# A change to a kernel

A Trainium2 kernel in raw Bass. Each change is traced through the code before it is run; then its result is given, and at the end why.

## The inputs

From the reference program:

~~~python
D_MODEL = 1024
BATCH = 1
SEQ = 256
DEPTH = 1
HEAD_DIM = 64
MOBA_HEADS = 8
NSA_HEADS = 8
NSA_GROUPS = 2
NSA_HPG = NSA_HEADS // NSA_GROUPS
N_HEADS_TOTAL = MOBA_HEADS + NSA_HEADS
MOBA_WIDTH = MOBA_HEADS * HEAD_DIM
NSA_WIDTH = NSA_HEADS * HEAD_DIM
NSA_KV_WIDTH = NSA_GROUPS * HEAD_DIM
MOBA_BLOCK = 256
MOBA_TOPK = 3
CMP_LEN = 32
CMP_STRIDE = 16
CMP_HIDDEN = 256
SEL_BLOCK = 64
SEL_TOPN = 16
WINDOW = 512
NUM_BUCKETS = 32
MAX_DISTANCE = 1024
Q_CHUNK = 64
EPS = 1e-6
NEG = -1e30
BIG = 1e30
SPLIT_SIZES = (MOBA_WIDTH, MOBA_WIDTH, MOBA_WIDTH, MOBA_WIDTH, NSA_WIDTH, NSA_KV_WIDTH, NSA_KV_WIDTH, NSA_KV_WIDTH, NSA_KV_WIDTH, NSA_KV_WIDTH, NSA_KV_WIDTH, 3 * NSA_HEADS, NSA_WIDTH, 2 * D_MODEL)
IN_WIDTH = sum(SPLIT_SIZES)
DEPTH_2 = 2
GRID_W = 64
CTX_LEN = 256
N_Q_HEADS = 8
N_KV_HEADS = 2
ATTN_WIDTH = N_Q_HEADS * HEAD_DIM
KV_WIDTH = 2 * N_KV_HEADS * HEAD_DIM
CONV_CH = D_MODEL - ATTN_WIDTH
CONF_K = 31
ROPE_AXIS_DIM = HEAD_DIM // 2
Q_BLOCK = 128
def setup_inputs(seed=0):
    out = dict(first_inputs(seed))
    for name, value in second_inputs(seed + 1).items():
        if name != "x":
            out[name + "_2"] = value
    for name, value in third_inputs(seed + 2).items():
        if name != "x":
            out[name + "_3"] = value
    return out
def setup_inputs(seed=0):
    import zlib
    import numpy as np
    out = dict(_drawn_inputs(seed))
    spreads = {}
    factors = {'q_norm_a': 2.928,
     'k_norm_a': 3.3,
     'q_norm_b': 4.051,
     'k_norm_cmp': 5.12,
     'k_norm_sel': 4.935,
     'k_norm_win': 4.574,
     'cmp_pos_k': 5.923,
     'cmp_pos_v': 2.68,
     'ev_q_g_2': 8.0,
     'ev_k_g_2': 8.0,
     'ev_ln_b_2': 4.265,
     'mem_norm_3': 8.0,
     'gla_gate_b_3': 3.329,
     'gla_out_norm_3': 13.427,
     'mem_qk_norm_3': 8.0,
     'conv_b_3': 2.91}
    for name, (base, spread) in spreads.items():
        noise = np.random.default_rng([zlib.crc32(name.encode()), seed]).standard_normal(out[name].shape)
        drawn = base * np.exp(spread * noise) if base else spread * noise
        out[name] = jnp.asarray(drawn.astype(out[name].dtype))
    for name, factor in factors.items():
        out[name] = (out[name] * factor).astype(out[name].dtype)
    return out
~~~

## The kernel

This version passes the check below. Parts that the changes do not touch are left out, as marked.

~~~python
from contextlib import ExitStack
import itertools
import math
import numpy as np
import concourse.bass as bass
from concourse import mybir
F32 = mybir.dt.float32
ALU = mybir.AluOpType
ACT = mybir.ActivationFunctionType
AX = mybir.AxisListType
D = 1024
S = 256
# ... lines 13 to 130 left out
    def signals(self, *names):
        self.n += 1
        for name in names:
            assert name not in self.at, name
            self.at[name] = self.n
        return self.sem, 1
# ... lines 137 to 217 left out
def program(nc, A, out, planned):
# ... lines 219 to 228 left out
    with ctx:
# ... lines 230 to 252 left out
        bank = [ctx.enter_context(nc.psum_tensor(f"bank{b}", [P, 512], F32)) for b in range(8)]
# ... lines 254 to 275 left out
        pe_s, act_s, dve_s, pool_s, sp_s = (Steps(sem(f"{e}_steps"), planned.get(e)) for e in ("pe", "act", "dve", "pool", "sp"))
# ... lines 277 to 289 left out
        def waits(eng, *marks):
            for steps, name in marks:
                eng.wait_ge(*steps.after(name))
        freed = {}
        def claim(*banks):
            for b in banks:
                for steps, name in freed.pop(b, ()):
                    nc.tensor.wait_ge(*steps.after(name))
        def lend(b, *marks):
            freed[b] = marks
# ... lines 300 to 319 left out
        def root_row_pe(tag, b):
            t_ = nc.tensor
            claim(b)
            waits(t_, (pool_s, f"{tag}.rstd"))
            for t in range(2):
                ins = t_.matmul(bank[b][:, P * t:P * t + P], stats[:, 4 + t:5 + t].to_broadcast([P, P]), ident, start=True, stop=True, skip_group_check=True)
# ... lines 326 to 331 left out
        def raw_pairs_pe(tag, j, b, before):
            t_ = nc.tensor
            claim(b)
# ... lines 335 to 358 left out
        def raw_turn_pe(tag, i, b, tiles, before, by):
            claim(b)
# ... lines 361 to 420 left out
        def rstd_pool(tag, a, b, c, width, by=dve_s, tile="", also=()):
# ... lines 422 to 425 left out
            half = constant("minus_half", b.shape[0]).to_broadcast(list(b.shape))
            g.tensor_tensor(c, b, half, ALU.pow).then_inc(*pool_s.signals(f"{tag}.rstd{tile}", *also))
# ... lines 428 to 437 left out
        def turn_rooted_pe(tag, items, norm):
            waits(nc.tensor, *rooted(norm))
            for i, (src, _, _, _) in enumerate(items):
                p, b = i // 2, turn_bank(tag, i // 2)
                if i % 2 == 0:
                    claim(b)
                for t in range(2):
                    at = 256 * (i % 2) + P * t
                    ins = nc.tensor.matmul(bank[b][:, at:at + P], src(t), roots[t], start=True, stop=True, skip_group_check=True)
# ... lines 447 to 452 left out
        def turn_pe(tag, items, before=(), tokens=P, tiles=2):
            waits(nc.tensor, *before)
            for i, (src, dst, _, _) in enumerate(items):
                p, b = i // 2, turn_bank(tag, i // 2)
                if i % 2 == 0:
                    claim(b)
# ... lines 459 to 465 left out
        def turn_evac(tag, items, parity, before=(), tokens=P, tiles=2):
# ... lines 467 to 502 left out
        def twice_dve(tag, src, dst, heads, before=()):
# ... lines 504 to 515 left out
        def dense_pe(name, lhsT, chunk=None, by=(act_s, dve_s), before=(), c0=0, n=None, last=True, late=(), late_k=None, beside=None):
# ... lines 517 to 523 left out
            for t in range(2):
                b = acc_banks(name) + t
                claim(b)
# ... lines 527 to 534 left out
        def dense_T_pe(name, rhs, blocks, by=(dve_s, dve_s), before=(), order=range(8), each=None):
# ... lines 536 to 539 left out
            for t in range(2):
                b = acc_banks(name) + t
                claim(b)
                for j in range(2 * t, min(2 * t + 2, blocks)):
                    for k in order:
                        if each and j == 0:
                            waits(t_, each(k))
                        ins = t_.matmul(bank[b][:, 256 * (j % 2):256 * (j % 2) + 256], w[:, k, P * j:P * j + P], rhs[:, k, :],
                                        start=(k == order[0]), stop=(k == order[-1]), skip_group_check=True)
                ins.then_inc(*pe_s.signals(f"{name}.acc{t}", *([f"used {name}"] if t else [])))
                lend(b, (by[t], f"{name}.free{t}"))
        def copy_acc(name, dst, tiles, before=(), scale=None):
# ... lines 552 to 563 left out
        def score_bank(i, scores):
            return bank[scores[i % len(scores)]]
# ... lines 566 to 574 left out
        def attention_pe(tag, units, before=(), also=None, scores=THREE):
            t_ = nc.tensor
            waits(t_, *before)
            claim(0, 1, 2, 3, 4, 5, 6, 7)
            ahead = len(scores)
            def score(i):
                u = units[i]
                t_.matmul(score_bank(i, scores)[:, 0:u["keys"]], u["q"], u["k"], start=True, stop=True)\
# ... lines 583 to 620 left out
            for b in scores:
# ... lines 622 to 624 left out
        def attention_act(tag, units, before=(), also=None, scores=THREE):
            a = nc.scalar
            waits(a, *before)
            for i in range(len(units) + 3):
# ... lines 629 to 637 left out
                if i < len(units):
# ... lines 639 to 643 left out
                    src = biased(i, n) if u["bias"] is not None else score_bank(i, scores)[:, 0:n]
# ... lines 645 to 654 left out
        def attention_dve(tag, units, before=(), also=None, scores=THREE):
# ... lines 656 to 659 left out
            for i in range(len(units) + 3):
# ... lines 661 to 663 left out
                if i < len(units):
# ... lines 665 to 667 left out
                    if u["bias"] is not None:
                        if i >= 3:
                            v.wait_ge(*act_s.after(f"{tag}.p{i - 3}"))
                        v.tensor_tensor_reduce(out=biased(i, n), in0=score_bank(i, scores)[:, 0:n], in1=u["bias"], scale=1.0,
                                               scalar=3e38, op0=ALU.add, op1=ALU.min, accum_out=row_min[:, i:i + 1])\
                            .then_inc(*dve_s.signals(f"{tag}.s{i}"))
                    else:
                        v.tensor_reduce(row_min[:, i:i + 1], score_bank(i, scores)[:, 0:n], AX.X, ALU.min)\
                            .then_inc(*dve_s.signals(f"{tag}.s{i}"))
                if 1 <= i <= len(units) and units[i - 1]["valid"] is not None:
                    j, u = i - 1, units[i - 1]
                    v.wait_ge(*act_s.after(f"{tag}.p{j}"))
                    pj = exponentials(j, u["keys"])
                    v.tensor_tensor(pj, pj, u["valid"], ALU.mult).then_inc(*dve_s.signals(f"{tag}.v{j}"))
                if 2 <= i < len(units) + 2:
                    j, u = i - 2, units[i - 2]
                    v.wait_ge(*act_s.after(f"{tag}.p{j}"))
                    if tag in OUT_BY_ACT and j >= 4:
                        v.wait_ge(*act_s.after(f"{tag}.o{j - 4}"))
                    v.reciprocal(one_over(j), row_sum[:, j:j + 1]).then_inc(*dve_s.signals(f"{tag}.r{j}"))
                if i >= 3 and tag not in OUT_BY_ACT:
                    j, u = i - 3, units[i - 3]
                    f = one_over(j) if u["factor"] is None else weight(j)
                    v.wait_ge(*dve_s.after(f"{tag}.r{j}" if u["factor"] is None else f"{tag}.f{j}"))
                    if u["add"]:
                        v.wait_ge(*dve_s.after(f"{tag}.o{j - 1}" if tag == "diff" else f"{tag}.o{j - 2}"))
                    v.wait_ge(*pe_s.after(f"{tag}.pv{j}"))
                    src = bank[j % 2][:, 0:u["dst"].shape[-1]]
                    if u["add"]:
                        v.scalar_tensor_tensor(out=u["dst"], in0=src, scalar=f, in1=u["dst"], op0=ALU.mult, op1=ALU.add)\
                            .then_inc(*dve_s.signals(f"{tag}.o{j}"))
                    else:
                        v.tensor_scalar(u["dst"], src, f, None, ALU.mult).then_inc(*dve_s.signals(f"{tag}.o{j}"))
                if also:
                    also(i)
# ... lines 703 to 709 stand in the diff
                    for i in (2 * s, 2 * s + 1):
                        if i >= ahead:
                            t_.wait_ge(*act_s.after(f"{tag}.p{i - ahead}"))
                    for i in (2 * s, 2 * s + 1):
                        t_.matmul(score_bank(i, scores)[:, 0:units[i]["keys"]], units[i]["q"], units[i]["k"], start=True, stop=True)\
                            .then_inc(*pe_s.signals(f"{tag}.qk{i}"))
                if 1 <= s <= n:
                    for m in range(2):
                        j = 2 * s - 2 + m
                        t_.wait_ge(*dve_s.after(f"{tag}.n{j}"))
                        if j >= 2:
                            t_.wait_ge(*act_s.after(f"{tag}.pt{j - 2}"))
                        p = exponentials(j, units[j]["keys"])
                        for k in range(units[j]["keys"] // P):
                            ins = t_.transpose(bank[6 + m][:, P * k:P * k + P], p[:, P * k:P * k + P], ident)
                        ins.then_inc(*pe_s.signals(f"{tag}.T{j}"))
                if s >= 2:
                    g = s - 2
                    for m in range(2):
                        t_.wait_ge(*act_s.after(f"{tag}.pt{2 * g + m}"))
                    if g >= 2:
                        t_.wait_ge(*act_s.after(f"{tag}.o{g - 2}"))
                    kt = len(units[2 * g]["v"])
                    for k, m in itertools.product(range(kt), range(2)):
                        ins = t_.matmul(bank[g % 2][HD * m:HD * m + HD, 0:P], units[2 * g + m]["v"][k], pT_buf[:, m, P * k:P * k + P],
                                        start=(k == 0), stop=(k == kt - 1), skip_group_check=True)
                    ins.then_inc(*pe_s.signals(f"{tag}.pv{g}"))
                if also:
                    also(s)
            for g in (n - 2, n - 1):
                lend(g % 2, (act_s, f"{tag}.o{g}"))
            for b in scores:
# ... lines 742 to 744 left out
        def paired_act(tag, units, outs, before=(), also=None, scores=THREE):
# ... lines 746 to 748 left out
            for s in range(n + 2):
                if s < n:
                    for i in (2 * s, 2 * s + 1):
# ... lines 752 to 755 left out
                        a.activation(exponentials(i, keys), score_bank(i, scores)[:, 0:keys], ACT.Exp, bias=row_min[:, i:i + 1], scale=-1.0,
# ... lines 757 to 771 left out
        def paired_dve(tag, units, before=(), also=None, scores=THREE):
# ... lines 773 to 775 left out
            for s in range(n + 2):
# ... lines 777 to 783 left out
                if s < n:
                    for i in (2 * s, 2 * s + 1):
                        v.wait_ge(*pe_s.after(f"{tag}.qk{i}"))
                        v.tensor_reduce(row_min[:, i:i + 1], score_bank(i, scores)[:, 0:units[i]["keys"]], AX.X, ALU.min)\
# ... lines 788 to 795 left out
        def residual_dve(name, half, gate=None, after=None):
            v = nc.vector
            for t in range(2):
                v.wait_ge(*pe_s.after(f"{name}.acc{t}"))
                src = bank[acc_banks(name) + t][:, 0:512]
                dst = x[:, t, 512 * half:512 * half + 512]
                if gate is not None:
                    tmp = s_buf[:, t, :]
                    v.tensor_tensor(tmp, src, gate[:, 512 * half:512 * half + 512], ALU.mult).then_inc(*dve_s.signals(f"{name}.free{t}"))
# ... lines 805 to 872 left out
        def ada_rows_pe(i):
# ... lines 874 to 877 left out
            if i == 0:
                claim(ADA_BANK)
            w = slot(name)
            for r in range(2):
                for j in range(4):
                    ins = t_.matmul(bank[ADA_BANK][32 * j:32 * j + 32, :], spad[:, j + 4 * r, C_AT - 2 * i:C_AT - 2 * i + 32], w[:, j + 4 * r, :],
                                    start=(i == 0 and r == 0), stop=(i == 11 and r == 1), skip_group_check=True)
# ... lines 885 to 888 left out
        def ada_columns_pe():
            t_ = nc.tensor
            t_.wait_ge(*act_s.after("ada.c0"))
            for b in range(4):
                t_.matmul(bank[ADA_BANK][:, 24 * b:24 * b + 24], ada_row[:, b // 2, P * (b % 2):P * (b % 2) + P], constant("fold")[:, 0:24],
                          start=True, stop=True, skip_group_check=True)
                for q in range(2):
                    ins = t_.matmul(bank[ADA_BANK][64 * q:64 * q + 64, 24 * b + 12:24 * b + 20], ada_row[:, q, b:256:4], constant("fold")[:, 12:20],
                                    start=True, stop=True, skip_group_check=True)
# ... lines 898 to 924 left out
        def ada_fold_pe(m):
            t_ = nc.tensor
            claim(FOLD_BANK)
            t_.wait_ge(*dve_s.after(f"used ada1_{ADA_BATCHES[m][3]}"))
            for j in range(4):
                ins = t_.matmul(bank[FOLD_BANK][32 * j:32 * j + 32, :], constant("one").to_broadcast([P, 32]), ada_sum[:, (4 * m + j) % 6, :],
                                start=True, stop=True, skip_group_check=True)
# ... lines 932 to 936 left out
        def ada_turn_pe(m):
            t_ = nc.tensor
            claim(FOLD_BANK)
            t_.wait_ge(*act_s.after(f"ada1.rows{m}"))
            for b in range(4):
                features = slice(b, 512, 4) if m == 1 else slice(P * b, P * b + P)
                ins = t_.matmul(bank[FOLD_BANK][:, 4 * b:4 * b + 4], ada_rows_of(m)[:, features], ident[:, 0:P:32],
                                start=True, stop=True, skip_group_check=True)
            ins.then_inc(*pe_s.signals(f"ada1.turn{m}"))
            lend(FOLD_BANK, (dve_s, f"ada1.m{m}"))
        def ada_turn_dve(m):
            nc.vector.wait_ge(*pe_s.after(f"ada1.turn{m}"))
            for half in range(2):
                i = ADA_BATCHES[m][2 * half]
                dst = mod[:, 1].rearrange("p v k c -> p (v k) c")[:, 4 * i:4 * i + 8, 0].rearrange("p (j b) -> p j b", b=4)
                src = bank[FOLD_BANK][:, 0:16].rearrange("p (b j) -> p j b", j=4)[:, 2 * half:2 * half + 2]
                nc.vector.tensor_tensor(dst, src, col("ada_b_2", 48 + 4 * i, 8).rearrange("p (j b) -> p j b", b=4), ALU.add)\
                    .then_inc(*dve_s.signals(*([f"ada1.m{m}"] if half else [])))
# ... lines 955 to 966 left out
        def gm_pe(c, t, k):
# ... lines 968 to 971 left out
            if k == 0:
                claim(GM_BANK)
# ... lines 974 to 1010 left out
        def block1_act():
# ... lines 1012 to 1055 left out
            attention_act("b1", units1, also=beside_act, scores=TWO)
# ... lines 1057 to 1069 left out
        def block1_dve():
# ... lines 1071 to 1096 left out
            for i in range(2):
                pos = col(("cmp_pos_k", "cmp_pos_v")[i], 0, 16)
                for g in range(2):
                    for half in range(2):
                        lo = 64 * half
                        src = bank[6 + i][lo:lo + 64, 256 * g + half:256 * g + half + 1]
                        src = bass.AP(src.tensor, src.offset, [list(src.ap[0]), [2, 16], [16, 15]])
                        v.tensor_tensor(win[i][lo:lo + 64, :, 15 * g:15 * g + 15], src,
                                        pos[lo:lo + 64].unsqueeze(2).to_broadcast([64, 16, 15]), ALU.add)\
                            .then_inc(*dve_s.signals(*([f"cmp.w{i}"] if g and half else [])))
# ... lines 1107 to 1145 left out
            attention_dve("b1", units1, also=beside_dve, scores=TWO)
# ... lines 1147 to 1189 left out
        def block1_pe():
# ... lines 1191 to 1214 left out
            for i in range(2):
                claim(6 + i)
# ... lines 1217 to 1223 left out
            for i in range(2):
# ... lines 1225 to 1227 left out
                claim(6 + i)
                for m in range(16):
                    j = m % 4
                    ins = t_.matmul(bank[6 + i][32 * j:32 * j + 32, 0:S], win[i][:, m, :], slot(name)[:, m, :], start=(m < 4), stop=(m >= 12),
                                    skip_group_check=True)
# ... lines 1233 to 1235 left out
            claim(6)
            for i in range(2):
                t_.wait_ge(*act_s.after(f"cmp.g{i}"))
                for j in range(2):
                    at = 32 * (2 * i + j)
                    ins = t_.matmul(bank[6][:, at:at + 32], p_buf[:, i, P * j:P * j + P], constant("fold"), start=True, stop=True, skip_group_check=True)
# ... lines 1242 to 1244 left out
            claim(7)
            t_.wait_ge(*act_s.after("cmp.gTc"))
            for dst, at, i in ((bank[7][0:32, 0:64], (0, 32), 0), (bank[7][0:15, 64:128], (0, 15), 1), (bank[7][0:15, 128:192], (15, 30), 1)):
                for j in range(2):
                    c0 = 32 * (2 * i + j)
                    ins = t_.matmul(dst, pT_buf[:, 0, c0 + at[0]:c0 + at[1]], w2[:, i, j, :], start=(j == 0), stop=(j == 1), skip_group_check=True)
# ... lines 1251 to 1254 left out
            claim(6)
# ... lines 1256 to 1264 left out
            attention_pe("b1", units1, before=turned("qa", qa_items) + turned("qb", qb_items) + [(dve_s, "cmp.kTc")],
                         also=beside_pe, scores=TWO)
# ... lines 1267 to 1302 left out
        shifted = [shifted01[:, 0], shifted01[:, 1], hT[:, :, :].rearrange("p k s -> p (k s)")[:, 0:4 * 288].rearrange("p (q u) -> p q u", u=288),
                   view(4608, 4, 288)]
        tap_w = [spare[:, D * k:D * k + D] if k < 3 else xn[:, 1, :] for k in range(4)]
        tap_w = [w.rearrange("p (q g c) -> p q g c", g=8, c=32) for w in tap_w]
        s_shift = [sem(f"shifted_{k}") for k in (1, 2, 3)]
        CONV_BANK = 5
# ... lines 1309 to 1315 left out
        def gates_pe(l):
            waits(nc.tensor, (dve_s, f"scales{l}"))
            for i, at in enumerate(gate_banks(l)):
                claim(at)
                for b in range(4):
                    if i < 2:
                        ins = nc.tensor.matmul(bank[at][:, P * b:P * b + P], mod[:, l, 2, 4 * i + b, 0:1].to_broadcast([P, P]), ident,
                                               start=True, stop=True, skip_group_check=True)
                        continue
                    for h in range(2):
                        ins = nc.tensor.matmul(bank[at][32 * b:32 * b + 32, P * h:P * h + P], mod[:, l, 5, 2 * b + h, 0:1].to_broadcast([P, 32]), ident,
                                               start=True, stop=True, skip_group_check=True)
                ins.then_inc(*pe_s.signals(f"gate{l}{i}"))
                lend(at, (act_s, f"gate{l}{i}"))
        def gates_act(l):
            if l == 0:
                waits(nc.scalar, (dve_s, "out1_1.x1"))
            for i, at in enumerate(gate_banks(l)):
                nc.scalar.wait_ge(*pe_s.after(f"gate{l}{i}"))
                if l and i == 2:
                    nc.scalar.wait_ge(moe_yc, N_EXPERTS)
                if i < 2:
                    nc.scalar.activation(gates[:, 0, 512 * i:512 * i + 512], bank[at][:, :], ACT.Copy).then_inc(*act_s.signals(f"gate{l}{i}"))
                else:
                    nc.scalar.activation(gate_y, bank[at][:, 0:256], ACT.Copy).then_inc(*act_s.signals(f"gate{l}{i}"))
        hx_items = feature_items(x, hT, 8, scale=lambda k: scale_col(0, 0, k), shift=lambda k: shift_col(0, 0, k))
        hctx_items = feature_items(ctx_raw, ctxT, 8, scale=lambda k: scale_col(0, 1, k), shift=lambda k: shift_col(0, 0, k, 1))
        twice_ctx, twice_own = p_buf[:, :, 0:256], p_buf[:, :, 256:512]
        kx_items = pair_items(twice_ctx, kxT[:, :, 0:S], 2) + pair_items(twice_own, kxT[:, :, S:2 * S], 2)
        qx_items = pair_items(qx, qxT, 4, -ATT_SCALE)
        units2 = []
        for h2, t, m in itertools.product(range(4), range(2), range(2)):
            h = 2 * h2 + m
            g, lo = h // 4, HD * m
            units2.append(unit(pair(qxT, h, t), kxT[lo:lo + HD, g, :], [kv[:, k, P + HD * g:P + HD * g + HD] for k in range(4)],
# ... lines 1351 to 1357 stand in the diff
            dense_pe("ev_ctx", other, chunk="ev_kv", before=turned("hctx", hctx_items), last=False)
            turn_rooted_pe("hx", hx_items, "n2")
            gates_pe(0)
            dense_pe("ev_own", own, chunk="ev_kv", before=turned("hx", hx_items))
            ada_fold_pe(2)
            for i in range(2):
                dense_T_pe(f"ev_glu{i}", hT, 4, by=(dve_s, act_s))
                if i == 0:
                    ada_turn_pe(2)
# ... lines 1367 to 1374 stand in the diff
                    waits(t_, (dve_s, "conv3"))
                    for k in range(4):
                        ins = t_.matmul(bank[LN_BANK][:, 0:S], ones128, cv[:, k, :], start=(k == 0), stop=(k == 3))
                    ins.then_inc(*pe_s.signals("ln0"))
                elif step == LN_AT + 2:
                    waits(t_, (act_s, "cv sq"))
                    for t in range(2):
                        for k in range(4):
                            ins = t_.matmul(bank[LN_BANK][:, t:t + 1], cv_sq[:, k, P * t:P * t + P], constant("one"), start=(k == 0), stop=(k == 3),
                                            skip_group_check=True)
                    ins.then_inc(*pe_s.signals("ln1"))
                elif step == LN_AT + 3:
                    waits(t_, (pool_s, "ln.rstd"))
                    for t in range(2):
# ... lines 1389 to 1407 stand in the diff
                        conv31_pe(CONV_AT[step], half)
                layer_norm_sums(step)
            paired_pe("b2", units2, before=turned("kx", kx_items) + turned("qx", qx_items), also=beside_b2)
            lend(LN_BANK, (dve_s, "ln y"))
            for i in range(2):
                dense_pe(f"ev_out{i}", lambda k: catT[:, k, :], by=(dve_s, dve_s), before=[(act_s, "b2.o7")], late=[(act_s, "ln silu")], late_k=4,
                         beside=beside_out(0) if i else None)
        def even_act():
            a = nc.scalar
            norm_act("n2", [(dve_s, "out1_1.x0")])
            copy_acc("ev_ctx", lambda t: kv[:, t, :], [0], before=[(dve_s, "out1_1.x1")])
            turn_evac("hx", hx_items, 0, before=[(dve_s, "scales0")])
            gates_act(0)
            copy_acc("ev_own", lambda t: kv[:, 2 + t, :], [0])
            ada_fold_act(2)
            loaded2(a, "mem")
            for t in range(2):
                a.activation(view(12928, 2, D)[:, t, :], mem_raw[0][:, t, :], ACT.Square, accum_out=stats[:, 104 + t:105 + t])\
                    .then_inc(*act_s.signals(*(["nmem.ss"] if t else [])))
            for i in range(2):
                a.wait_ge(*pe_s.after(f"ev_glu{i}.acc1"))
                a.activation(pT_buf[:, i, :], bank[acc_banks(f"ev_glu{i}") + 1][:, :], ACT.Sigmoid).then_inc(*act_s.signals(f"ev_glu{i}.free1"))
                if i:
                    a.activation(stats[:, 126:127], constant("one"), ACT.Exp).then_inc(*act_s.signals("exp table"))
                else:
                    turn_evac("hm0", hm_items[0], 0)
                    waits(a, (act_s, "nmem.ss"), (dve_s, "glu0"))
                    for j, q in itertools.product(range(4), range(4)):
                        a.dma_start(shifted01[32 * j:32 * j + 32, :, q, 0:SHIFTED], glu[32 * q:32 * q + 32, 0:2, j:j + SHIFTED]).then_inc(s_shift[0], 16)
            for t in range(2):
                a.wait_ge(*pe_s.after(f"ev_q.acc{t}"))
                a.activation(qx[:, t, :], bank[acc_banks("ev_q") + t][:, :], ACT.Copy).then_inc(*act_s.signals(f"ev_q.free{t}"))
                a.wait_ge(*act_s.latest())
                a.activation(q_sq[:, t, :], qx[:, t, :], ACT.Square).then_inc(*act_s.signals(f"q sq{t}"))
            turn_evac("kx", kx_items, 0)
            turn_evac("qx", qx_items, 0)
            def beside_b2(step):
                if step == LN_AT + 1:
                    a.wait_ge(*dve_s.after("cv centred"))
                    a.activation(cv_sq, cv, ACT.Square).then_inc(*act_s.signals("cv sq"))
            paired_act("b2", units2, [catT[:, g // 2, P * (g % 2):P * (g % 2) + P] for g in range(8)], before=[(dve_s, "glu1")], also=beside_b2)
            a.wait_ge(*dve_s.after("ln y"))
# ... lines 1450 to 1456 stand in the diff
            k = 2 * second
            v.wait_ge(*pe_s.after(f"conv{k + 1}"))
            v.tensor_tensor(cv[:, k:k + 2, :], bank[CONV_BANK][:, :].rearrange("p (k s) -> p k s", s=S),
                            col("ev_conv_b_2", k, 2).unsqueeze(2).to_broadcast([P, 2, S]), ALU.add).then_inc(*dve_s.signals(f"conv{k + 1}"))
        def rope_dve(tag, buf, heads, tmp):
            v = nc.vector
            q = buf.rearrange("p t (h d) -> p t h d", d=HD)
            x1, x2 = q[:, :, :, 0:32], q[:, :, :, 32:64]
            n = 2 * heads * 32
            t1, t2 = (tmp[:, i, 0:n].rearrange("p (t h d) -> p t h d", h=heads, d=32) for i in range(2))
            trig = [constant(c).rearrange("p (t d) -> p t d", d=32).unsqueeze(2).to_broadcast([P, 2, heads, 32]) for c in ("cos", "sin")]
            v.wait_ge(*dve_s.latest())
            for o, a, b in ((t1, x1, trig[1]), (t2, x2, trig[1]), (x1, x1, trig[0]), (x2, x2, trig[0])):
                for t in range(2):
                    v.tensor_tensor(o[:, t], a[:, t], b[:, t], ALU.mult).then_inc(*dve_s.signals())
                v.wait_ge(*dve_s.latest())
            v.tensor_tensor(x1, x1, t2, ALU.subtract).then_inc(*dve_s.signals())
            v.tensor_tensor(x2, x2, t1, ALU.add).then_inc(*dve_s.signals(tag))
            v.wait_ge(*dve_s.latest())
        def rope_gains_dve():
            v = nc.vector
            for i, (trig, half) in enumerate(itertools.product(("cos", "sin"), range(2))):
                g = row(1, "ev_q_g_2", 32 * half, 32).unsqueeze(1).to_broadcast([P, 2, 32])
                v.tensor_tensor(q_trig[i], constant(trig).rearrange("p (t d) -> p t d", d=32), g, ALU.mult).then_inc(*dve_s.signals())
        q_ss = [stats[:, at:at + 16] for at in (16, 40, 64)]
        def rope_raw_dve(t):
            v = nc.vector
            q = qx[:, t, :].rearrange("p (h d) -> p h d", d=HD)
            x1, x2 = q[:, :, 0:32], q[:, :, 32:64]
            t1, t2 = (s_buf[:, i, 256 * t:256 * t + 256].rearrange("p (h d) -> p h d", d=32) for i in range(2))
            c1, c2, s1, s2 = (b[:, t].unsqueeze(1).to_broadcast([P, 8, 32]) for b in q_trig)
# ... lines 1488 to 1503 left out
            v.wait_ge(*pool_s.after(f"ev_q_g.rstd{t}"))
            v.wait_ge(*dve_s.latest())
            v.tensor_tensor(q, q, q_ss[2][:, 8 * t:8 * t + 8].unsqueeze(2).to_broadcast([P, 8, HD]), ALU.mult)\
                .then_inc(*dve_s.signals(*(["rope q"] if t else [])))
        def even_dve():
            v = nc.vector
            norm_dve("n2")
            v.memset(glu, 0.0).then_inc(*dve_s.signals())
            copy_acc("ev_ctx", lambda t: kv[:, t, :], [1])
            turn_evac("hx", hx_items, 1)
            loaded2(v, "rows1")
            rope_gains_dve()
            copy_acc("ev_own", lambda t: kv[:, 2 + t, :], [1])
            v.wait_ge(*dve_s.latest())
            v.wait_ge(*pe_s.after("hx.T3"))
            head_norm_dve("ev_k_g", kv[:, :, 0:P], 2, row(1, "ev_k_g_2"), scratch_to=s_buf4, tiles=4, before=[(act_s, "ev_own.free0")])
            rope_dve("rope k", kv[:, 2:4, 0:P], 2, s_buf)
            twice_dve("twice ctx", kv[:, 0:2, 0:P], twice_ctx, 2)
            twice_dve("twice own", kv[:, 2:4, 0:P], twice_own, 2)
            ada_turn_dve(2)
            for i in range(2):
                v.wait_ge(*pe_s.after(f"ev_glu{i}.acc0"))
                v.wait_ge(*act_s.after(f"ev_glu{i}.free1"))
                v.tensor_tensor(glu[:, 2 * i:2 * i + 2, 15:15 + S], bank[acc_banks(f"ev_glu{i}")][:, :].rearrange("p (k s) -> p k s", s=S),
                                pT_buf[:, i, :].rearrange("p (k s) -> p k s", s=S), ALU.mult).then_inc(*dve_s.signals(f"ev_glu{i}.free0", f"glu{i}"))
            rope_raw_dve(0)
            rope_raw_dve(1)
            for t in range(2):
                rope_root_dve(t)
            v.wait_ge(*dve_s.latest())
            turn_evac("kx", kx_items, 1)
# ... lines 1535 to 1542 stand in the diff
                    v.wait_ge(*dve_s.latest())
                    v.tensor_tensor(cv, cv, mean.unsqueeze(1).to_broadcast([P, 4, S]), ALU.subtract).then_inc(*dve_s.signals("cv centred"))
                elif step == LN_AT + 2:
                    v.wait_ge(*pe_s.after("ln1"))
                    v.tensor_copy(stats[:, 16:18], bank[LN_BANK][:, 0:2]).then_inc(*dve_s.signals("ln.ss"))
                elif step == LN_AT + 3:
                    scales_dve(1)
                    v.wait_ge(*pe_s.after("ln2"))
                    v.tensor_tensor(cv, cv, bank[LN_BANK][:, 0:S].unsqueeze(1).to_broadcast([P, 4, S]), ALU.mult).then_inc(*dve_s.signals("ln y"))
            paired_dve("b2", units2, also=conv_and_norm)
            waits(v, (act_s, "gate02"))
            residual_dve("ev_out0", 0, gates[:, 0, :])
            residual_dve("ev_out1", 1, gates[:, 0, :])
        def context_pool():
            waits(nc.gpsimd, (pe_s, "ada.e0"), (dve_s, "y.e3"), (dve_s, "branch_a0.free1"))
            nc.gpsimd.dma_start(ctx_raw, A["ctx_2"][0].rearrange("(t p) d -> p t d", p=P)).then_inc(s_side2["ctx"], 16)
            waits(nc.gpsimd, (dve_s, "scales0"), (pe_s, "used ada0_11"))
            nc.gpsimd.dma_start(rows[:, 0:ROW_AT[1][1]], A["rows1"].partition_broadcast(P)).then_inc(s_side2["rows1"], 16)
            norm_in_place_pool("nctx")
        def load_mem(l):
            nc.gpsimd.dma_start(mem_raw[l], A["mem_3"][0].rearrange("(t p) d -> p t d", p=P)).then_inc(s_side2["mem"], 16)
        def even_pool():
            g = nc.gpsimd
            waits(g, (pe_s, "hctx.T3"))
            load_mem(0)
            norm_pool("n2")
            head_norm_pool("ev_k_g", 2, tiles=4)
            rstd_pool("nmem", stats[:, 104:106], stats[:, 106:108], mem_root, D, by=act_s)
            waits(g, (pe_s, "hx.T3"), (pe_s, "ada1.turn1"))
            tap_weights_pool([0, 3])
            g.wait_ge(*pe_s.after("ada1.fold2"))
# ... lines 1574 to 1583 left out
        def tap_weights_pool(tiles):
            for k in tiles:
                w = col("ev_conv_w_2", 32 * k, 32).rearrange("p (q g) -> p q g", g=8)
                for q in range(4):
                    ins = nc.gpsimd.tensor_tensor(tap_w[k][:, q], constant("fold").unsqueeze(1).to_broadcast([P, 8, 32]),
                                                  w[:, q].unsqueeze(2).to_broadcast([P, 8, 32]), ALU.mult)
                    ins.then_inc(*pool_s.signals(*([f"tap weights{k}"] if q == 3 else [])))
        def shift_pool(k):
            for j, q in itertools.product(range(4), range(4)):
                nc.gpsimd.dma_start(shifted[k][32 * j:32 * j + 32, q, 0:SHIFTED], glu[32 * q:32 * q + 32, k, j:j + SHIFTED]).then_inc(s_shift[k - 1], 16)
# ... lines 1594 to 1627 left out
        def router_pe(l, t, ks):
            for k in ks:
                ins = nc.tensor.matmul(bank[logits_bank(l)][:, N_EXPERTS * t:N_EXPERTS * t + N_EXPERTS], hT[:, k, P * t:P * t + P], w_rs[:, k, :],
                                       start=(t == 0 and k == 0), stop=(k == 7), skip_group_check=True)
            return ins
        def beside_out(l):
            tag = f"moe{l}"
            def beside(t, k):
# ... lines 1636 to 1638 left out
                if k == 0:
                    claim(logits_bank(l), logits_bank(l) + 1, 4, 5)
# ... lines 1641 to 1652 left out
                elif k == 4:
                    claim(6)
# ... lines 1655 to 1837 left out
        def moe_pe(l):
# ... lines 1839 to 1842 left out
            def mem_kv(n):
                name, b = f"memkv{l}", 2 - logits_bank(l)
                for t, i in itertools.islice(mem_steps, n):
                    if i == 0:
                        claim(b + t)
# ... lines 1848 to 1858 left out
            claim(7, 4)
# ... lines 1860 to 1872 left out
            claim(4, 5, 6, 7)
# ... lines 1874 to 1884 left out
            t_.matmul(bank[5][:, 0:N_EXPERTS], constant("before"), chosen[:, 0, :], start=True, stop=True, skip_group_check=True)
            t_.matmul(bank[5][:, N_EXPERTS:2 * N_EXPERTS], constant("before"), chosen[:, 1, :], start=True, stop=False, skip_group_check=True)
            t_.matmul(bank[5][:, N_EXPERTS:2 * N_EXPERTS], ones128, chosen[:, 0, :], start=False, stop=True, skip_group_check=True)\
                .then_inc(*pe_s.signals(f"{tag}.place"))
            mem_kv(1)
            for t in range(2):
                waits(t_, (dve_s, f"{tag}.onehot{t}"), (act_s, f"{tag}.xn{t}"))
                for k in range(8):
                    ins = t_.matmul(now_bank(k), xn[:, t, P * k:P * k + P], onehot_g[:, t, 0:CUT], start=(t == 0 and k % 2 == 0), stop=(t == 1), skip_group_check=True)
# ... lines 1894 to 1902 left out
            def serve(i, b):
# ... lines 1904 to 1923 left out
                for c in range(4):
                    w = await_part(c)
                    at = 256 * (c // 2)
                    for k in range(4):
                        for j in range(4):
                            ins = t_.matmul(bank[4][32 * j:32 * j + 32, at:at + 256], xs_now[b][:, 4 * (c % 2) + k, :],
                                            w(k)[:, 256 * j:256 * j + 256], start=(c % 2 == 0 and k == 0), stop=(c % 2 == 1 and k == 3),
                                            skip_group_check=True)
# ... lines 1932 to 1939 left out
                for c in range(2):
                    w = await_part(4 + c)
                    for k in range(4):
                        f = 4 * c + k
                        for j in range(4):
                            ins = t_.matmul(bank[6][32 * j:32 * j + 32, 0:256], hidT[b][:, f % 2, 32 * (f // 2):32 * (f // 2) + 32],
                                            w(k)[:, 256 * j:256 * j + 256], start=(f == 0), stop=(f == 7), skip_group_check=True)
# ... lines 1947 to 1949 left out
                if opens:
                    claim(0, 1, 2, 3)
                for j in range(4):
                    for t in range(2):
                        ins = t_.matmul(bank[j][:, 256 * t:256 * t + 256], scatter[b][32 * j:32 * j + 32, t, :], ys[b][32 * j:32 * j + 32, :],
                                        start=(opens and t == 0), stop=False, skip_group_check=True)
# ... lines 1956 to 2012 left out
        def short_dve():
# ... lines 2014 to 2022 left out
            for i in range(8):
# ... lines 2024 to 2030 left out
                for tap in range(3):
                    v.wait_ge(*dve_s.latest())
                    w = col("sc_conv_w_2", 8 * tap + i)
                    if tap == 0:
                        v.tensor_scalar(y, z[:, 0:S], w, None, ALU.mult).then_inc(*dve_s.signals())
                    else:
                        v.scalar_tensor_tensor(out=y, in0=z[:, tap:tap + S], scalar=w, in1=y, op0=ALU.mult, op1=ALU.add).then_inc(*dve_s.signals())
# ... lines 2038 to 2067 left out
        def final_pool():
            g = nc.gpsimd
            half = constant("minus_half").to_broadcast([P, 2])
# ... lines 2071 to 2073 left out
            g.tensor_tensor(stats[:, 6:8], stats[:, 8:10], half, ALU.pow).then_inc(*pool_s.signals("final.rstd"))
# ... lines 2075 to 2080 left out
            g.tensor_tensor(stats[:, 4:6], stats[:, 12:14], half, ALU.pow).then_inc(*pool_s.signals("na0.rstd0", "na0.rstd"))
# ... lines 2082 to 2092 left out
        def rows_turn_pe(l, t, before):
            waits(nc.tensor, *before)
            for i in range(2):
                b = 4 + 2 * t + i
                claim(b)
# ... lines 2098 to 2111 left out
        def beside_memory_pe(name, step):
            for t, k in BESIDE[2 * step:2 * step + 2]:
                b = acc_bank(name, t)
                if k == 0:
                    claim(b)
# ... lines 2117 to 2151 left out
        def gla_low_pe():
            t_ = nc.tensor
            loaded2(t_, "w_low")
            claim(4)
# ... lines 2156 to 2159 left out
        def gla_z_pe():
            t_ = nc.tensor
            loaded2(t_, "gate_w")
            claim(4, 5)
# ... lines 2164 to 2166 left out
        def gla_sums_pe():
            t_ = nc.tensor
            t_.wait_ge(*dve_s.after("log a"))
            claim(6, 7)
            for t in range(2):
                t_.matmul(bank[4 + t][:, 0:384], constant("cumsum"), log_a[:, t, :], start=True, stop=True)
                t_.matmul(bank[6 + t][:, 0:384], constant("chunksum"), log_a[:, t, :], start=True, stop=True, skip_group_check=True)
            for t in range(2):
                for h in range(NH3):
                    at = 384 + 4 * h + 2 * t
                    ins = t_.matmul(bank[6][0:DK, at:at + 2], log_a[:, t, DK * h:DK * h + DK],
                                    constant("chunksum")[:, 0:65:64], start=True, stop=True, skip_group_check=True)
# ... lines 2179 to 2183 left out
        def gla_states_pe():
            t_ = nc.tensor
            waits(t_, (dve_s, "kdec"), (dve_s, "gla2.free1"), (act_s, "gla2.free0"))
            claim(0, 1, 2, 3, 4, 5)
            for n in range(3):
                t, lo = n // 2, 64 * (n % 2)
                for h in range(NH3):
                    ins = t_.matmul(bank[2 * n + h // 2][0:DK, DV * (h % 2):DV * (h % 2) + DV], kdec[lo:lo + 64, t, DK * h:DK * h + DK],
                                    p3[1][lo:lo + 64, t, 768 + DV * h:768 + DV * h + DV], start=True, stop=True, skip_group_check=True)
# ... lines 2193 to 2195 left out
        def gate_r_pe(steps):
            t_ = nc.tensor
            w = slot("gla3")
            for t, k in steps:
                if k == 0:
                    claim(6 + t)
# ... lines 2202 to 2205 left out
        def gla_pe():
# ... lines 2207 to 2210 left out
            claim(0, 1, 2, 3, 4, 5)
            waits(t_, *turned("past", past_items), *turned("future", future_items))
            for i in range(2 * NH3 + 1):
                if i < 2 * NH3:
# ... lines 2215 to 2218 left out
                    t_.matmul(bank[4 + i % 2][:, 0:P], kieT[:, h, q0], qeT[:, h, q0], start=True, stop=True, skip_group_check=True)
                    t_.matmul(bank[4 + i % 2][:, P:2 * P], keT[:, h, q0], qieT[:, h, q0], start=True, stop=True, skip_group_check=True)\
                        .then_inc(*pe_s.signals(f"score{i}"))
                    gate_r_pe(r_steps[4 + 2 * i:6 + 2 * i])
                if i >= 1:
# ... lines 2224 to 2229 left out
                    ins = t_.matmul(out_[:, 0:DV], scoreT[j % 2], p3[1][:, t, 768 + DV * h:768 + DV * h + DV], start=True, stop=False, skip_group_check=True)
                    for n in range(max(1, 2 * t), 2 * t + 2):
                        lo = 64 * (n % 2)
                        ins = t_.matmul(out_[lo:lo + 64, 0:DV], qeT[:, h, 64 * n:64 * n + 64], state[n][:, h, :], start=False, stop=True,
                                        skip_group_check=True)
# ... lines 2235 to 2367 left out
        def down_bank(l, half, t):
            last = acc_banks(f"up{l}_{FF_TILES // 2 - 1}")
            return (2 - last if half == 0 else last) + t
        HALVES = ((0, 0), (1, 0), (0, 1), (1, 1))
        rstd_row = view(9760, S)
        def first_up_pe(l):
# ... lines 2374 to 2378 left out
            claim(b, b + 1)
            waits(t_, (act_s, f"{tag}.e0"), (act_s, f"{tag}.e1"))
            def part(j, ks):
                for k in ks:
                    ins = t_.matmul(bank[b + j // 2][:, 256 * (j % 2):256 * (j % 2) + 256], w[:, k, P * j:P * j + P], xT[:, k, :],
                                    start=(k == 0 and j % 2 == 0), stop=(k == 7), skip_group_check=True)
# ... lines 2385 to 2389 left out
            claim(4)
            t_.wait_ge(*pool_s.after(f"nf{l}.rstd0"))
            t_.wait_ge(*pool_s.after(f"nf{l}.rstd"))
            for t in range(2):
                ins = t_.matmul(bank[4][:, P * t:P * t + P], stats[:, 4 + t:5 + t].to_broadcast([P, P]), ident, start=True, stop=True, skip_group_check=True)
# ... lines 2395 to 2403 left out
        def ffn_pe(l):
# ... lines 2405 to 2410 left out
            for c in range(6):
# ... lines 2412 to 2415 left out
                for half, t in HALVES if c == 5 else ((0, 0), (0, 1), (1, 0), (1, 1)):
                    b = down_bank(l, half, t)
                    if c == 0:
                        claim(b)
                    if (l, c, half, t) == (0, 5, 1, 1):
                        for i in range(2):
                            raw_turn_pe("ha1", i, 4 + i, [(0, 4 * i + n) for n in range(4)], [(dve_s, "down0.x10")], (act_s, dve_s)[i])
                    for k in range(w.shape[1]):
                        f = 4 * c + k
                        ins = t_.matmul(bank[b][:, :], actT[:, f, P * t:P * t + P], w[:, k, 512 * half:512 * half + 512],
                                        start=(f == 0), stop=(f == FF_TILES - 1))
                    marks = [f"down{l}.{half}{t}"] if c == 5 else []
                    if half and t:
# ... lines 2429 to 2431 left out
            for half, t in HALVES:
                lend(down_bank(l, half, t), (dve_s, f"down{l}.x{half}{t}"))
# ... lines 2434 to 2444 left out
        def ffn_dve(l):
# ... lines 2446 to 2454 left out
            for i in range(n + 1):
                if i < n:
# ... lines 2457 to 2463 left out
                    for tap in range(3):
                        for j in range(4):
                            f = FF_TILES * (j // 2) + 2 * i + j % 2
                            w = col("conv_w_3", 132 * l + 44 * tap + f)
                            src, dst = up_buf[i % 2][:, j, tap:tap + S], conv_buf[i % 2][:, j, :]
                            if tap == 0:
# ... lines 2470 to 2473 left out
                            ins.then_inc(*dve_s.signals(*([f"up{l}_{i}.c"] if tap == 2 and j == 3 else [])))
# ... lines 2475 to 2481 left out
            for half, t in HALVES:
                v.wait_ge(*pe_s.after(f"down{l}.{half}{t}"))
                dst = x[:, t, 512 * half:512 * half + 512]
                v.tensor_tensor(dst, dst, bank[down_bank(l, half, t)][:, :], ALU.add).then_inc(*dve_s.signals(f"down{l}.x{half}{t}"))
                if (l, half, t) == (0, 0, 1):
# ... lines 2487 to 2539 left out
        def third_act():
# ... lines 2541 to 2547 left out
            attention_act("mem0", mem_units[0], scores=TWO, also=lambda step: piece3(0, 3, 0) if step == 6 else None)
# ... lines 2549 to 2551 left out
            attention_act("diff", diff_units, scores=FOUR)
# ... lines 2553 to 2566 left out
            attention_act("mem1", mem_units[1], scores=TWO, also=lambda step: piece3(1, 2, 0) if step == 6 else None)
# ... lines 2568 to 2576 left out
        def third_dve():
# ... lines 2578 to 2601 left out
            attention_dve("mem0", mem_units[0], scores=TWO, also=beside_mem0)
# ... lines 2603 to 2614 left out
            attention_dve("diff", diff_units, scores=FOUR, also=diff_beside_dve)
# ... lines 2616 to 2636 left out
            attention_dve("mem1", mem_units[1], scores=TWO, also=beside_mem1)
# ... lines 2638 to 2648 left out
        def third_pe():
# ... lines 2650 to 2667 left out
            def first_third_pe():
                name = "diff4"
                w, b = slot(name), acc_banks(name)
                def part(t, js):
                    if t or js[0] == SUMS[0]:
                        claim(b + t)
# ... lines 2674 to 2695 left out
            attention_pe("mem0", mem_units[0], scores=TWO, before=turned("mq0", mem_items[0]), also=lambda step: beside_memory_pe("diff3", step))
            turn_pe("dq", diff_items, before=[(dve_s, "diff k")])
            attention_pe("diff", diff_units, scores=FOUR, before=turned("dq", diff_items) + [(act_s, "diff3.free0")])
# ... lines 2699 to 2717 left out
            attention_pe("mem1", mem_units[1], scores=TWO, before=turned("mq1", mem_items[1]), also=lambda step: beside_memory_pe("gla2", step))
# ... lines 2719 to 2863 left out
~~~

## The check

Each version is built for the chip and then run in the instruction-level simulator with its race detector on. The run must end, and the outputs must be finite and agree with the reference within bounds. A version can fail by a data race, a semaphore race, a deadlock, NaN or inf, wrong values, a read of memory that it has not written, or a refusal by the build. The simulator fills memory that was never written with NaN and refuses most reads of bytes that still belong to an earlier tile.

## Change 1, to the kernel above

~~~diff
--- before.py
+++ after.py
@@ -703,7 +703,7 @@
         def paired_pe(tag, units, before=(), also=None, scores=THREE):
             t_ = nc.tensor
             waits(t_, *before)
-            claim(0, 1, 2, 3, 4, 5, 6, 7)
+            claim(0, 1, *scores, 6, 7)
             ahead, n = len(scores), len(units) // 2
             for s in range(n + 2):
                 if s < n:
@@ -1351,7 +1351,7 @@
                                512, qx[:, t, HD * h:HD * h + HD]))
         q_trig = [small[:, 256 + 64 * i:320 + 64 * i].rearrange("p (t d) -> p t d", d=32) for i in range(4)]
         q_sq = flat_xn[:, 0:1024].rearrange("p (t n) -> p t n", t=2)
-        CONV_AT = {0: 0, 1: 1, 3: 2, 4: 3}
+        CONV_AT = {1: 2, 2: 3}
         def even_pe():
             t_ = nc.tensor
             own, other = (lambda k: hT[:, k, :]), (lambda k: ctxT[:, k, :])
@@ -1367,8 +1367,24 @@
                     loaded2(t_, "mem")
                     turn_pe("hm0", hm_items[0])
             dense_pe("ev_q", own, by=(act_s, act_s))
+            def conv31_pe(k, half):
+                if half == 0:
+                    if k % 2 == 0:
+                        claim(CONV_BANK)
+                    t_.wait_ge(s_shift[max(0, k - 1)], 16 * 16)
+                    waits(t_, (pool_s, f"tap weights{k}"))
+                for g in range(4 * half, 4 * half + 4):
+                    for q in range(4):
+                        ins = t_.matmul(bank[CONV_BANK][32 * q:32 * q + 32, S * (k % 2):S * (k % 2) + S], tap_w[k][:, q, g, :],
+                                        shifted[k][:, q, 4 * g:4 * g + S], start=(g == 0), stop=(g == 7), skip_group_check=True)
+                if half and k % 2:
+                    ins.then_inc(*pe_s.signals(f"conv{k}"))
+                    lend(CONV_BANK, (dve_s, f"conv{k}"))
             turn_pe("kx", kx_items, before=[(dve_s, "twice own")])
+            for k, half in ((0, 0), (0, 1), (1, 0)):
+                conv31_pe(k, half)
             turn_pe("qx", qx_items, before=[(dve_s, "rope q")])
+            conv31_pe(1, 1)
             def layer_norm_sums(step):
                 if step == LN_AT:
                     claim(LN_BANK)
@@ -1389,19 +1405,6 @@
                         ins = t_.matmul(bank[LN_BANK][:, P * t:P * t + P], stats[:, 64 + t:65 + t].to_broadcast([P, P]), ident, start=True, stop=True,
                                         skip_group_check=True)
                     ins.then_inc(*pe_s.signals("ln2"))
-            def conv31_pe(k, half):
-                if half == 0:
-                    if k % 2 == 0:
-                        claim(CONV_BANK)
-                    t_.wait_ge(s_shift[max(0, k - 1)], 16 * 16)
-                    waits(t_, (pool_s, f"tap weights{k}"))
-                for g in range(4 * half, 4 * half + 4):
-                    for q in range(4):
-                        ins = t_.matmul(bank[CONV_BANK][32 * q:32 * q + 32, S * (k % 2):S * (k % 2) + S], tap_w[k][:, q, g, :],
-                                        shifted[k][:, q, 4 * g:4 * g + S], start=(g == 0), stop=(g == 7), skip_group_check=True)
-                if half and k % 2:
-                    ins.then_inc(*pe_s.signals(f"conv{k}"))
-                    lend(CONV_BANK, (dve_s, f"conv{k}"))
             def beside_b2(step):
                 if step in CONV_AT:
                     for half in range(2):
@@ -1450,7 +1453,7 @@
             for k in range(4):
                 a.activation(catT[:, 4 + k, :], cv[:, k, :], ACT.Silu, bias=col("ev_ln_b_2", k), scale=col("ev_ln_g_2", k))\
                     .then_inc(*act_s.signals(*(["ln silu"] if k == 3 else [])))
-        LN_AT = 6
+        LN_AT = 4
         LN_BANK = CONV_BANK
         def conv31_dve(second):
             v = nc.vector
@@ -1535,8 +1538,8 @@
             turn_evac("qx", qx_items, 1)
             mean = s_buf[:, 0, 0:S]
             def conv_and_norm(step):
-                if step in (2, 5):
-                    conv31_dve(step == 5)
+                if step in (0, 3):
+                    conv31_dve(step == 3)
                 elif step == LN_AT + 1:
                     v.wait_ge(*pe_s.after("ln0"))
                     v.tensor_scalar(mean, bank[LN_BANK][:, 0:S], 1.0 / 512, None, ALU.mult).then_inc(*dve_s.signals("ln0"))
~~~

### Trace

1. Hunks in order.
- `paired_pe`: the claim goes from all eight banks to `claim(0, 1, *scores, 6, 7)`.
- `CONV_AT`: from `{0: 0, 1: 1, 3: 2, 4: 3}` to `{1: 2, 2: 3}`.
- `even_pe`: `conv31_pe` is defined before `turn_pe("kx")`. Calls (0,0), (0,1), (1,0) stand between the kx and qx turns, and (1,1) stands after qx. Touched: bank 5, `s_shift[0]`, `tap_w[0]`, `tap_w[1]`, `shifted[0]`, `shifted[1]`.
- The old definition goes.
- `LN_AT`: 6 becomes 4, for the PE, ACT and DVE hooks.
- `conv_and_norm`: `conv31_dve` moves from steps 2 and 5 to 0 and 3.

2. Is the moved closure complete? `CONV_BANK`, `tap_w`, `shifted`, `s_shift` are bound in the enclosing program before `even_pe`, and `t_` is bound at its top. The moved body is the same text. Each (k, half) still occurs once: 0 and 1 before b2, 2 at step 1, 3 at step 2. The names "conv1" and "conv3" are therefore signalled once each, so the assert in `signals` holds.

3. Bank 5 against the attention. `paired_pe` writes `bank[g % 2]`, that is 0 and 1, `bank[6 + m]`, that is 6 and 7, and the score banks. The old version ran conv 0 into bank 5 at step 0 of the same loop and left it half filled while scores went on, so the default `THREE` cannot contain 5 in a version that gives right values. Dropping 5 from the claim leaves no bank of the attention unclaimed.

4. Does anyone still wait for the former user of bank 5? `conv31_pe(0, 0)` runs `claim(CONV_BANK)`, which pops `freed[5]` and waits its marks. The whole-bank claim used to do that, and now it happens earlier. After conv 1, `lend(CONV_BANK, (dve_s, "conv1"))` puts a mark there. Had the claim in `paired_pe` stayed whole, it would have waited for DVE "conv1", which DVE makes only after the qk reductions of step 0: a cycle. The narrowed claim is what avoids it.

5. Could a turn use bank 5 in the middle of the convolution? `turn_pe("qx")` claims `turn_bank("qx", p)` for p = 0, 1 while conv 1 is half summed. If either bank were 5, `freed` would hold nothing and `start=True` would destroy the sum. The function body is left out, so no fault can be rested on it. For kx the claim of conv 0 would wait for the evacuation, so kx is safe in any bank.

6. The accumulation bits. Conv 0 ends at g=7 before conv 1 starts at g=0. The Trainium skill's PSUM page says a starting matmul clears bits over the bank and written quadrants, not the data. Columns 0:256 are then complete, so clearing does no harm. Conv 1 is open between (1,0) and (1,1) in columns 256:512, and no printed matmul touches bank 5 there. The four q writes go to different quadrants, and within each quadrant one group is open.

7. The early waits on the PE. Conv 0 and 1 need `s_shift[0]` at 256. ACT issues 4 × 4 = 16 DMAs of 16 each, total 256, after "glu0" and "nmem.ss" inside the i = 0 trip; no other printed line increments that semaphore, and only the full total passes. ACT reaches those DMAs after evacuating hm0, which the PE turned inside its own ev_glu loop. ACT needs nothing from kx or qx first.

8. The tap weights. "tap weights0" follows `(pe_s, "hx.T3")` and `(pe_s, "ada1.turn1")`, both long past. "tap weights1" lies in the omitted pool lines after `ada1.fold2`. Fold 2 is issued by `ada_fold_pe(2)` before ev_glu, so that printed wait is satisfied. What else stands there is not printed. The pool must also give "ev_q_g.rstd" before "rope q", and its inputs come from ev_q, issued before the convs. No printed edge makes the pool wait for qx.

9. DVE and ACT while PE waits. DVE runs the rope, then kx evacuation, then qx evacuation; rope needs ev_q, ACT squares and the pool. None needs conv. ACT runs ev_q copies, squares, kx, qx, likewise. So the PE can stall at conv 0 without holding what it waits for.

10. First trips of b2. PE step 0: qk0, qk1. DVE step 0: reduces them, then `conv31_dve(False)` waits "conv1", already issued before b2, and writes `cv[:, 0:2]`. PE step 1: qk2, qk3, transposes of 0 and 1, then the claim for conv 2 waits DVE "conv1". DVE produces it at step 0 wherever the hook stands relative to that step's own work, since step 0 needs only qk0 and qk1 from the PE. No cycle.

11. Middle trips. PE step 2 gives conv 3 after `s_shift[1]`, `s_shift[2]` and weights 2, 3. DVE step 3 reads bank 5 after "conv3". PE step 4 claims 5, waiting DVE "conv3", then writes ln0 with a further wait on it. DVE step 5 takes ln0 and makes "cv centred". ACT step 5 squares, PE step 6 makes ln1, DVE step 6 makes "ln.ss", the pool the root, PE step 7 ln2, DVE step 7 "ln y". Each arrow keeps the old step differences, and step 7 precedes the last step, n + 1 = 9 with 16 units. The shift DMAs for k = 2, 3 are asked for two steps sooner; the pool lines issuing them are out of sight.

12. Is `cv` written over live bytes at step 0? Its address is not printed. The write follows qk0, and hence the marks `turned("kx")` and `turned("qx")`, plus PE "conv1" after every earlier PE read. Between steps 0 and 2 only attention traffic differs, and `cv` was live during b2 already. The shift DMAs reading `glu` overlapped that write before too, as shift 3 was awaited only at step 4.

13. The tail. "ln y" now comes at DVE step 7, and `lend(LN_BANK, (dve_s, "ln y"))` after `paired_pe` still names it. `scales_dve(1)` moves from step 9 to 7, after `ada_turn_dve(2)` on the same engine; its body is left out. ACT waits "ln y" before the Silu as before.

14. Forecast: the moves agree with one another, and the narrowed claim removes the cycle the early lend would have made. The riskiest new access is conv 0 and 1 into bank 5 before b2, closed by `claim(CONV_BANK)`, the 256 wait and the tap-weight wait. Remaining doubt lies in unprinted turn banks and pool waits. A pass is expected.

Verdict before the run: it passes the check (chance of passing: 80 in 100).

### Result

The version passed the check. It also gave the right result on a Trainium2 chip.

## Why change 1 passed

A near version deadlocked:

~~~text
DeadlockException: Deadlock detected!
simulate(): machine quiescent with 25 timeline(s) still parked — deadlock:
  core 0 I-1389: parked on SemWait { wait: SyncWait { sync_type: semaphore, id: 120, ant_name: Some("dve_steps"), wait_mode: sem_ge_imm, wait_value: Some(544), wait_reg: None }, receive_overhead_ns: 8 }
  core 0 I-158: parked on SemWait { wait: SyncWait { sync_type: semaphore, id: 118, ant_name: Some("pe_steps"), wait_mode: sem_ge_imm, wait_value: Some(349), wait_reg: None }, receive_overhead_ns: 0 }
[cut]
~~~

From that version to this one:

~~~diff
--- before.py
+++ after.py
@@ -704,5 +704,5 @@
             t_ = nc.tensor
             waits(t_, *before)
-            claim(0, 1, 2, 3, 4, 5, 6, 7)
+            claim(0, 1, *scores, 6, 7)
             ahead, n = len(scores), len(units) // 2
             for s in range(n + 2):
~~~

The easiest place to break it is the head of `paired_pe`. Conv 0 and 1 are now issued before the attention, and `lend(CONV_BANK, (dve_s, f"conv{k}"))` leaves bank 5 marked with DVE's "conv1". DVE makes that mark only in the hook of its own b2 loop, `conv31_dve(step == 3)` at step 0.

With `claim(0, 1, 2, 3, 4, 5, 6, 7)`, PE would wait for "conv1" before issuing qk0. DVE would still be at `v.wait_ge(*pe_s.after(f"{tag}.qk{i}"))`. The line `claim(0, 1, *scores, 6, 7)` drops bank 5, so the mark stays in `freed` until `claim(CONV_BANK)` for conv 2 at PE step 1, after qk0 and qk1.

The near version differs in this line alone. Its message shows I-1389 parked on `dve_steps` at 544 and I-158 on `pe_steps` at 349. The message names the semaphores waited on, but neither the parked engines nor the marks, and only two of 25 parked timelines are printed. The deciding rule is the code's own: `claim` waits for every mark lent on each bank it names.

The trace in hindsight. The forecast was right. Step 4 decided it by naming the cycle the whole-bank claim would close; step 10 showed why waiting at conv 2 is safe. Step 4 assumed that the DVE hook runs after the qk reductions, a position not printed; the near version's deadlock supports it. Step 5 rested on the unprinted `turn_bank`, step 8 on the unprinted pool lines that make weights 1, and step 12 on the unprinted place of `cv`. The pass clears those doubts in the simulator, and the chip run gave the right result. Step 7's statement about `s_shift[0]` also leaned on unprinted calls, since `shift_pool` would increment it for k = 1.

To carry over. When work on a PSUM bank moves ahead of a loop whose other engine releases that bank only inside the loop, check every bank claim at the loop's head for the new mark.
